# A change to a kernel

A Trainium2 kernel in Tile. Each change is traced through the code before it is run; then its result is given, and at the end why.

## The inputs

From the reference program:

~~~python
D_MODEL = 1024
BATCH = 1
SEQ = 512
DEPTH = 2
N_A_LAYERS = DEPTH // 2
N_B_LAYERS = DEPTH - N_A_LAYERS
CONV_WIDTH = 31
HEAD_DIM = 64
N_HEADS = D_MODEL // HEAD_DIM
N_KV_HEADS = N_HEADS // 4
GROUP = N_HEADS // N_KV_HEADS
WINDOW = 128
BLOCK = 128
N_BUCKETS = 32
MAX_DISTANCE = 128
D_FF = -(-8 * D_MODEL // (3 * 256)) * 256
EPS = 1e-6
NEG_INF = -1e30
kernel_name = "yoco_conformer_swa_sink_hybrid"
_drawn_inputs = setup_inputs
def setup_inputs(seed: int = 0) -> dict:
    key = jax.random.key(seed)
    ks = jax.random.split(key, 24)
    f32 = jnp.float32
    D, HD, KVD = D_MODEL, N_HEADS * HEAD_DIM, N_KV_HEADS * HEAD_DIM
    nrm = lambda k, shape, scale: jax.random.normal(k, shape, f32) * scale
    gain = lambda k, shape: 1.0 + 0.05 * jax.random.normal(k, shape, f32)
    return {
        "x": jax.random.normal(ks[0], (BATCH, SEQ, D), f32),
        "norm_mix": gain(ks[1], (DEPTH, D)),
        "norm_ffn": gain(ks[2], (DEPTH, D)),
        "conv_w_pw1": nrm(ks[3], (N_A_LAYERS, D, 2 * D), D ** -0.5),
        "conv_b_pw1": nrm(ks[4], (N_A_LAYERS, 2 * D), 0.02),
        "conv_w_dw": nrm(ks[5], (N_A_LAYERS, CONV_WIDTH, D), CONV_WIDTH ** -0.5),
        "conv_b_dw": nrm(ks[6], (N_A_LAYERS, D), 0.02),
        "conv_ln_g": gain(ks[7], (N_A_LAYERS, D)),
        "conv_ln_b": nrm(ks[8], (N_A_LAYERS, D), 0.02),
        "conv_w_pw2": nrm(ks[9], (N_A_LAYERS, D, D), D ** -0.5),
        "conv_b_pw2": nrm(ks[10], (N_A_LAYERS, D), 0.02),
        "norm_kv": gain(ks[11], (D,)),
        "w_kv": nrm(ks[12], (D, 2 * KVD), D ** -0.5),
        "w_q": nrm(ks[13], (N_B_LAYERS, D, HD), D ** -0.5),
        "w_o": nrm(ks[14], (N_B_LAYERS, HD, D), HD ** -0.5),
        "sinks": nrm(ks[15], (N_B_LAYERS, N_HEADS), 0.5),
        "rel_bias": nrm(ks[16], (N_BUCKETS, N_HEADS), 0.5),
        "ffn_w_up": nrm(ks[17], (DEPTH, D, 2 * D_FF), D ** -0.5),
        "ffn_w_down": nrm(ks[18], (DEPTH, D_FF, D), D_FF ** -0.5),
        "norm_final": gain(ks[19], (D,)),
    }
def setup_inputs(seed=0):
    import zlib
    import numpy as np
    out = dict(_drawn_inputs(seed))
    spreads = {}
    factors = {'conv_b_pw1': 3.659, 'conv_ln_b': 4.162, 'norm_kv': 4.739, 'sinks': 8.0}
    for name, (base, spread) in spreads.items():
        noise = np.random.default_rng([zlib.crc32(name.encode()), seed]).standard_normal(out[name].shape)
        drawn = base * np.exp(spread * noise) if base else spread * noise
        out[name] = __import__('jax').numpy.asarray(drawn.astype(out[name].dtype))
    for name, factor in factors.items():
        out[name] = (out[name] * factor).astype(out[name].dtype)
    return out
~~~

## The kernel

This version passes the check below. Parts that the changes do not touch are left out, as marked.

~~~python
from contextlib import ExitStack, nullcontext
import numpy as np
import concourse.bass as bass
import concourse.tile as tile
from concourse import mybir
from concourse.masks import make_identity
from concourse._compat import with_exitstack
F32 = mybir.dt.float32
F32R = mybir.dt.float32r
AF = mybir.ActivationFunctionType
ALU = mybir.AluOpType
PSUM = bass.MemoryType.PSUM
DRAM = bass.MemoryType.DRAM
P = 128
D = 1024
S = 512
FF = 2816
KT = D // P
FT = FF // P
TAPS = 31
PAD = TAPS - 1
NH = 16
HD = 64
NBLK = S // P
BAND = 2 * P
NBUCKET = 32
EPS = 1e-6
NEG = -1e30
N_WARM = 9
HALVES0 = ((0, 2), (2, 5), (5, 8), (8, 11))
HALVES1 = ((0, 3), (3, 6), (6, 9))
PLAIN = (2, 2)
LAST = (9, 11)
N_DOWN = 3
D_ORDER = (0, 1, 3, 2, 4, 5, 6)
KV_ORDER = (0, 1, 4, 5, 2, 3, 6, 7)
ROUNDS = (3, 4, 3, 4, 3, 4, 4, 5)
N_DIAG = (0, 0, 0, 0, 0, 0, 0, 4)
N_DVE = (9, 8, 9, 8, 9, 8, 8, 4)
ROUND_COLS = [4 * sum(ROUNDS[:ct]) for ct in range(KT + 1)]
Q_HEADS = [g * 8 + s * 4 + j for g in range(2) for j in range(4) for s in range(2)]
HEAD_COLS = np.concatenate([np.arange(h * HD, (h + 1) * HD) for h in Q_HEADS])
PARAM_COLS = {}
# ... lines 44 to 48 left out
NPARAM = _c
def chunk_plan():
    plan = []
    def pw1():
        plan.extend(("pw1", ct, half) for ct in range(KT) for half in range(2))
    def pw2():
        for g in range(2):
            for kp in range(KT // 2):
                plan.append(("pw2", kp, g))
    def ups(layer, lo, hi):
        for pair in range(lo, hi):
            if pair >= PLAIN[layer]:
                plan.extend(("prod", layer, pair, j) for j in range(7))
                continue
            for half in range(2):
                for which in range(2):
                    plan.append(("up", layer, pair, half, which))
    def ffn(layer, lo, hi):
        ups(layer, lo, hi)
        if lo:
            plan.extend(("dprod", layer, (lo, ms), j) for ms in range(2) for j in D_ORDER)
            return
        for g in range(2):
            for kp in range(lo, hi):
                plan.append(("down", layer, kp, g))
    pw1()
    pw2()
    for part in HALVES0:
        ffn(0, *part)
    for half in range(2):
        for part in range(2):
            plan.append(("kv", part, half))
    for quarter in range(4):
        for half in range(2):
            plan.append(("q", half, quarter))
    for part in range(2):
# ... lines 85 to 87 left out
    for part in HALVES1:
# ... lines 89 to 94 left out
PLAN = chunk_plan()
CHUNKS = [c for c in dict.fromkeys(PLAN) if "prod" not in c[0]]
# ... lines 97 to 100 left out
CHUNK_AT = {c: i for i, c in enumerate(CHUNKS)}
# ... lines 102 to 128 left out
def lay_rounds(w):
    taps = w["conv_w_dw"][0].reshape(TAPS, KT, 4, 32)
    t = np.empty((4, 32, ROUND_COLS[-1]), np.float32)
    for ct, r in enumerate(ROUNDS):
        j = TAPS - N_DIAG[ct] - 4 * r
        part = taps[j:j + 4 * r, ct].reshape(r, 4, 4, 32)
        t[:, :, ROUND_COLS[ct]:ROUND_COLS[ct + 1]] = part.transpose(1, 3, 2, 0).reshape(4, 32, 4 * r)
    return t.reshape(P, -1)
def lay_params(w):
    vecs = {
        "mix0": w["norm_mix"][0], "mix1": w["norm_mix"][1],
        "ffn0": w["norm_ffn"][0], "ffn1": w["norm_ffn"][1],
        "b1": w["conv_b_pw1"][0], "bdw": w["conv_b_dw"][0],
        "lng": w["conv_ln_g"][0], "lnb": w["conv_ln_b"][0],
        "b2": w["conv_b_pw2"][0], "kv": w["norm_kv"], "fin": w["norm_final"],
    }
    return np.concatenate([vecs[n].reshape(-1, P) for n in PARAM_COLS]).T.copy()
def band_onehot():
    dist = np.arange(128)
    half = NBUCKET // 2
    ratio = np.log(np.maximum(dist, 1).astype(np.float32) / half) / np.float32(np.log(128 / half))
    large = np.minimum(half + (ratio * (NBUCKET - half)).astype(np.int32), NBUCKET - 1)
    bucket = np.where(dist < half, dist, large)
    t = np.zeros((NBUCKET + 1, 3 * P), np.float32)
    t[NBUCKET, :] = 1.0
    for j in range(128, 256):
        t[NBUCKET, j] = 0.0
        t[bucket[255 - j], j] = 1.0
    return t
@with_exitstack
def hybrid_trunk(ctx: ExitStack, tc: tile.TileContext, xT, W, prm_in, wdw_in, rnd_in, sinks, relb, onehot, fin, out):
    nc = tc.nc
    cpool = ctx.enter_context(tc.tile_pool(name="const", bufs=1))
    quads = ctx.enter_context(tc.tile_pool(name="quads", bufs=11))
    wpool = ctx.enter_context(tc.tile_pool(name="wts", bufs=5))
    tmp = ctx.enter_context(tc.tile_pool(name="tmp", bufs=5))
    small = ctx.enter_context(tc.tile_pool(name="small", bufs=4))
    ps = ctx.enter_context(tc.tile_pool(name="ps", bufs=8, space=PSUM))
    dpool = ctx.enter_context(tc.tile_pool(name="dram", bufs=1, space=DRAM))
    ctr = [0]
    def uid(s):
        ctr[0] += 1
        return f"{s}{ctr[0]}"
    def bank():
        return ps.tile([P, 512], F32, tag="bank", name=uid("bank"))
    def quad(dt=F32R):
        return quads.tile([P, 4, 512], dt, tag="quad", name=uid("quad"))
    def temp():
        return tmp.tile([P, 512], F32, tag="tmp", name=uid("tmp"))
    def f32(ap):
        return ap.bitcast(F32)
# ... lines 180 to 187 left out
    def width(i):
        return N_DOWN * 256 if PLAN[i][0] == "dprod" else 1024
    def load_block(i):
        kind, layer, key, j = PLAN[i]
        if j == 0:
            four[kind, layer, key] = str_pool[0].tile([P, 3, 1024], F32, tag="blocks", name=uid("blocks"))
        if j < 2:
            w = width(i)
            def part(half, which):
                return W[CHUNK_AT[{"prod": "up", "dprod": "dn"}[kind], layer, key, half, which]][:, 0:w]
            f = four[kind, layer, key]
            r = four[kind, layer, key, j] = wpool.tile([P, 1024], F32, tag="raw", name=uid("raw"), bufs=4)
# ... lines 200 to 219 left out
    def load(upto):
        while stream["dma"] < min(len(PLAN), upto):
# ... lines 222 to 239 left out
            r = wpool.tile([P, 1024], F32, tag="raw", name=uid("raw"), bufs=4)
# ... lines 241 to 243 left out
    def advance():
        u = stream["use"]
        load(u + dma_ahead[0])
        while stream["split"] < min(len(PLAN), u + SPLIT_AHEAD, split_limit[0]):
            i = stream["split"]
            if i >= stream["dma"]:
                return
            split_chunk(i)
    def split_chunk(i):
        r = block(i) if "prod" in PLAN[i][0] else raws.pop(i)
        w = width(i)
        stream["split"] = i + 1
        hi = wpool.tile([P, 1024], F32R, tag="whi", name=uid("whi"))[:, 0:w]
        lo = wpool.tile([P, 1024], F32R, tag="wlo", name=uid("wlo"))[:, 0:w]
        with ExitStack() as hold:
            for ins in held[0]:
                hold.enter_context(tc.issue_after(ins))
            done = (nc.scalar.copy(hi, r).ins, lo_engine[0].tensor_sub(lo, r, f32(hi)).ins)
        splits[i] = (hi, lo)
        return done
    class Turn:
        last = None
        def __call__(self, op, *args, **kw):
            with tc.issue_after(self.last) if self.last is not None else nullcontext():
                self.last = op(*args, **kw).ins
    jobs, background, rate, seen = [], [], [0], [0]
    def job(gen, *points):
        jobs.append([gen, points, 0])
    def due_at(points, g):
        for (g0, n0), (g1, n1) in zip(points, points[1:]):
            if g <= g1:
                return n0 + (n1 - n0) * (g - g0) / (g1 - g0)
        return 1 << 30
    def pace():
        g = seen[0] = seen[0] + 1
        for j in list(jobs):
            while j[2] < due_at(j[1], g):
                j[2] += 1
                if next(j[0], "end") == "end":
                    jobs.remove(j)
                    break
    def tick(n):
        while n > 0 and background:
            if next(background[0], "end") == "end":
                background.pop(0)
            else:
                n -= 1
    def flush():
        for j in jobs:
            for _ in j[0]:
                pass
        jobs.clear()
        tick(1 << 30)
# ... lines 297 to 311 left out
    def in_turn(*args, **kw):
        with tc.issue_after(turn[0]) if turn[0] is not None else nullcontext():
            turn[0] = nc.tensor.matmul(*args, **kw).ins
    def mm3_in_turn(out, w, x, start, stop):
        in_turn(out, w[0], x[0], start=start, stop=False)
        in_turn(out, w[0], x[1], start=False, stop=False)
        in_turn(out, w[1], x[0], start=False, stop=stop)
    def mm3(out, w, x, start, stop, **kw):
        nc.tensor.matmul(out, w[0], x[0], start=start, stop=False, **kw)
        nc.tensor.matmul(out, w[0], x[1], start=False, stop=False, **kw)
        nc.tensor.matmul(out, w[1], x[0], start=False, stop=stop, **kw)
    class Act:
        def __init__(self, n):
            self.q = [tuple(quad() for _ in range(2)) for _ in range(-(-n // 4))]
        def __getitem__(self, i):
            a, b = self.q[i // 4]
            return a[:, i % 4, :], b[:, i % 4, :]
    HALF = (slice(0, 256), slice(256, 512))
    hT = cpool.tile([P, KT, S], F32, tag="h", name="h")
    h = [hT[:, i, :] for i in range(KT)]
    prm = cpool.tile([P, NPARAM], F32, tag="prm", name="prm")
    conv_stage = ExitStack()
    cv = conv_stage.enter_context(tc.tile_pool(name="conv", bufs=2))
    wdw = cv.tile([P, KT, TAPS], F32, tag="wdw", name="wdw", bufs=1)
    nc.scalar.dma_start(prm, prm_in)
    warm = small.tile([P, 4], F32, tag="warm", name="warm")
# ... lines 338 to 340 left out
    for i in range(2):
        early.append(tuple(wpool.tile([P, 1024], dt, tag=tag, name=uid(tag), **kw) for dt, tag, kw in
                           ((F32, "raw", dict(bufs=4)), (F32R, "whi", {}), (F32R, "wlo", {}))))
    rnd = cv.tile([P, ROUND_COLS[-1]], F32, tag="rnd", name="rnd", bufs=1)
    nc.scalar.dma_start(early[0][0][:, 0:256], W[0][:, 0:256])
    nc.scalar.dma_start(rnd, rnd_in)
    def load_x(a, b):
        nc.sync.dma_start(hT[:, a:b, :], xT[a:b].rearrange("k p s -> p k s"))
# ... lines 349 to 358 left out
    ones_c = cpool.tile([P, 1], F32, tag="ones_c", name="ones_c")
    nc.gpsimd.memset(ones_c, 1.0)
    ones_m = cpool.tile([P, P], F32, tag="ones_m", name="ones_m")
# ... lines 362 to 365 left out
    ident = cpool.tile([P, P], F32, tag="ident", name="ident")
    make_identity(nc, ident)
    eye = cpool.tile([P, 32], F32, tag="eye", name="eye")
# ... lines 369 to 371 left out
    mhalf = cpool.tile([P, 4], F32, tag="mhalf", name="mhalf")
    nc.gpsimd.memset(mhalf, -0.5)
    def col(name, i):
        c = PARAM_COLS[name] + i
        return prm[:, c:c + 1]
    class Rms:
        def __init__(self, bc, matmul=None):
            self.acc = {}
            self.bc = bc
            self.stage = 0
            self.matmul = matmul or nc.tensor.matmul
        def add(self, t, eng=nc.gpsimd, own=False):
            sq = temp()
            if own:
                eng.tensor_mul(sq, t, t)
            else:
                nc.scalar.square(sq, t)
            if eng in self.acc:
                eng.tensor_add(sq, self.acc[eng], sq)
            self.acc[eng] = sq
        def step1(self):
            if self.stage:
                return
            self.stage = 1
            st = bank()
            parts = [(i, a) for a in self.acc.values() for i in range(NBLK)]
            for n, (i, a) in enumerate(parts):
                self.matmul(st[:, i:i + 1], a[:, i * P:(i + 1) * P], ones_c, start=n == 0, stop=n == len(parts) - 1)
            ms = small.tile([P, 4], F32, tag="ms", name=uid("ms"))
            self.had = nc.vector.tensor_scalar(ms, st[:, 0:4], 1.0 / D, EPS, op0=ALU.mult, op1=ALU.add).ins
            self.rs = small.tile([P, 4], F32, tag="rs", name=uid("rs"))
            nc.gpsimd.tensor_tensor(self.rs, ms, mhalf, op=ALU.pow)
        def step2(self):
            self.step1()
            if self.stage != 2:
                self.stage = 2
                nc.scalar.copy(self.bc, spread(self.rs, self.matmul))
            return self.bc
    def spread(cols, matmul):
        pb = bank()
        for n in range(NBLK):
            matmul(pb[:, n * P:(n + 1) * P], cols[:, n:n + 1].to_broadcast([P, P]), ident, start=n == 0,
                   stop=n == NBLK - 1, skip_group_check=True)
        return pb
    def new_bc():
        return tmp.tile([P, 512], F32, tag="rsbc", name=uid("rsbc"), bufs=1)
    def split_scaled(dst, src, g):
        return (nc.scalar.mul(dst[0], src, g).ins,
                nc.vector.scalar_tensor_tensor(dst[1], src, g, f32(dst[0]), op0=ALU.mult, op1=ALU.subtract).ins)
    def split(dst, src):
        nc.scalar.copy(dst[0], src)
        nc.vector.tensor_sub(dst[1], src, f32(dst[0]))
    def cut(pair, tok):
        return pair[0][:, tok], pair[1][:, tok]
    def down_group(keys, act_of, begun=None):
        banks = begun or [bank() for _ in range(4)]
        last = len(keys) - 1
        for ci, (key, kts) in enumerate(keys):
# ... lines 430 to 435 left out
            for k, m in order:
                sl = slice(m * P, (m + 1) * P)
                w, x = (whi[:, k, sl], wlo[:, k, sl]), act_of(kts + k)
                mm3(banks[m], w, x, ci == 0 and k == 0, ci == last and k == 1, skip_group_check=begun is not None)
        return banks
    def ffn_part(layer, part, xg, rms=None, on_h=None, right=None):
        lo, hi = (HALVES0, HALVES1)[layer][part]
        if lo:
            down_prod(layer, lo, ffn_prod(layer, lo, hi, xg, Rights()), on_h)
# ... lines 445 to 447 left out
        if hi > plain:
            flush()
            hids.append(ffn_prod(layer, plain, hi, right))
        hid = [t for pairs, n in zip(hids, (plain - lo, hi - plain)) for t in (pairs[i] for i in range(2 * n))]
        for g in range(2):
# ... lines 453 to 458 left out
    def halves(t):
        return t.rearrange("p (m s) -> p m s", m=2)
    class Rights:
        SLOT = (0, 1, 2, 4, 5, 3, 6)
        def __init__(self):
            self.hi, self.lo = [], []
        def add(self):
            for t in (self.hi, self.lo):
                if len(t) < N_DOWN - 1:
                    q = quads.tile([P, 8, 256], F32R, tag="quad", name=uid("quad"))
                else:
                    q = hid_pool[0].tile([P, 8, 256], F32R, tag="hid", name=uid("hid"))
                t.append(q)
        def put(self, slot, src):
            n = src.shape[1]
            split(tuple(t[-1][:, slot:slot + n, :] for t in (self.hi, self.lo)), src)
        def finish(self, b1, b2):
            self.add()
            t = halves(temp())
            nc.vector.tensor_sub(t[:, 0], b1[:, 0], b2[:, 0])
            nc.vector.tensor_sub(t[:, 1], b2[:, 1], b2[:, 0])
            self.put(0, b1)
            nc.vector.scalar_tensor_tensor(b2[:, 0], t[:, 0], -1.0, b2[:, 1], op0=ALU.mult, op1=ALU.subtract)
            self.put(2, b2)
            self.put(4, t)
            nc.vector.scalar_tensor_tensor(b1[:, 1], b2[:, 0], -1.0, b1[:, 1], op0=ALU.mult, op1=ALU.subtract)
            self.put(6, b1[:, 1:2])
        def factor(self, j, k):
            return tuple(t[k][:, self.SLOT[j], :] for t in (self.hi, self.lo))
    def down_prod(layer, lo, hid, on_h):
        last = N_DOWN - 1
        for ms in range(2):
            a, b, c = (bank() for _ in range(3))
            def rows(half, tok):
                return hT[:, 4 * half + 2 * ms:4 * half + 2 * ms + 2, tok]
            def add(half, tok, src, op=ALU.add):
                t = rows(half, tok)
                nc.vector.tensor_tensor(t, t, src.rearrange("p (m s) -> p m s", m=2), op=op)
            def product(j, w, dst, ks, first, stop):
                order = [(k, m) for m in range(2) for k in ks] if len(ks) > 1 else [(k, m) for k in ks for m in range(2)]
                for n, (k, m) in enumerate(order):
                    sl = slice(m * P, (m + 1) * P)
                    mm3(dst[:, m * 256:(m + 1) * 256], (w[0][:, k, sl], w[1][:, k, sl]), hid.factor(j, k),
                        first and n == 0, stop and n == len(order) - 1, skip_group_check=True)
            def whole(j, dst, first, stop):
                product(j, get("dprod", layer, (lo, ms), j), dst, range(N_DOWN), first, stop)
# ... lines 505 to 525 left out
    def ffn_up(layer, lo, hi, xg, rms):
        hid = Act(2 * (hi - lo))
        def evac(pair, banks):
            rs_bc = rms.step2()
            for m in range(2):
                t1, t2 = temp(), temp()
                nc.vector.tensor_mul(t1, banks[m], rs_bc)
                nc.scalar.activation(t1, t1, AF.Silu)
                nc.vector.tensor_mul(t2, banks[2 + m], rs_bc)
                nc.gpsimd.tensor_mul(t2, t1, t2)
                split(hid[2 * (pair - lo) + m], t2)
        for pair in range(lo, hi):
            banks = [bank() for _ in range(4)]
            for half in range(2):
                for which in range(2):
# ... lines 541 to 544 left out
                    for k, m in order:
                        sl = slice(m * P, (m + 1) * P)
                        mm3(banks[which * 2 + m], (whi[:, k, sl], wlo[:, k, sl]), xg[half * 4 + k],
                            half == 0 and k == 0, half == 1 and k == 3)
# ... lines 549 to 552 left out
    def right_factors(row, x, tiles):
        b = [[t[:, n] for n in range(2)] for t in tiles]
        t3 = tiles[0][:, 2]
        def parts(j, src, sign=1):
            hi, lo = quad_of(j)
            if sign > 0:
                nc.scalar.copy(hi, src)
                nc.vector.tensor_sub(lo, src, f32(hi))
            else:
                nc.scalar.mul(hi, src, -1.0)
                nc.vector.scalar_tensor_tensor(lo, src, -1.0, f32(hi), op0=ALU.mult, op1=ALU.subtract)
        def quad_of(j):
            q = quads.tile([P, 2, 4, 256], F32R, tag="quad", name=uid("quad"))
            x[j] = q
            return tuple(q[:, n].rearrange("p k s -> p (k s)") for n in range(2))
        def rows(half):
            for k in range(4):
                i = half * 4 + k
                dst = tiles[half][:, 0:2].rearrange("p j (k s) -> p j k s", k=4)[:, :, k, :]
                row(i, dst)
                if k % 2:
                    yield
# ... lines 575 to 596 left out
    def ffn_prod(layer, lo, hi, xs, rights=None):
        hid = Act(2 * (hi - lo)) if rights is None else rights
        for pair in range(lo, hi):
            a, b, c = (bank() for _ in range(3))
            g1, g2 = temp(), temp()
            def hidden(u, g, tok):
                nc.vector.scalar_tensor_tensor(g, u, -1.0, g, op0=ALU.mult, op1=ALU.mult)
                if rights is not None:
                    return
                i = 2 * (pair - lo)
                split(tuple(q[:, i % 4:i % 4 + 2, tok] for q in hid.q[i // 4]), halves(g))
            def product(j, dst, first, last):
                whi, wlo = get("prod", layer, pair, j)
                x = xs[j]
                for n, (k, m) in enumerate((k, m) for m in range(2) for k in range(4)):
                    sl = slice(m * P, (m + 1) * P)
                    mm3(dst[:, m * 256:(m + 1) * 256], (whi[:, k, sl], wlo[:, k, sl]), (x[:, 0, k, :], x[:, 1, k, :]),
                        first and n == 0, last and n == 7, skip_group_check=True)
            def copied(src):
                t = temp()
                nc.scalar.copy(t, src)
                return t
            product(0, a, True, False)
            nc.scalar.copy(g1, a)
            product(1, b, True, True)
            nc.vector.tensor_add(g1, b, g1)
            nc.scalar.activation(g1, g1, AF.Silu)
            product(2, a, False, False)
            nc.scalar.copy(g2, a)
            product(3, c, True, False)
            t3 = copied(c)
# ... lines 628 to 639 left out
        def __init__(self, gains, eng=nc.gpsimd):
            self.gains, self.eng = gains, eng
            self.x, self.rms = None, None
        def on_h(self, i):
            g = self.gains[0]
            if self.x is None:
                self.x = {g: Act(KT)}
                self.rms = Rms(new_bc())
            self.split = split_scaled(self.x[g][i], h[i], col(g, i))
            self.rms.add(h[i], self.eng)
        def later(self):
            for g in self.gains[1:]:
                self.x[g] = Act(KT)
                for i in KV_ORDER:
                    with tc.issue_after(self.split[0]), tc.issue_after(self.split[1]):
                        split_scaled(self.x[g][i], h[i], col(g, i))
                    yield
    def four_by(dt=F32):
        return [q[:, i, :] for q in (quad(dt), quad(dt)) for i in range(4)]
    with conv_stage:
        sk = cpool.tile([P, NH], F32, tag="sk", name="sk")
        fd = dpool.tile([16, NH, 3 * P], F32, tag="fd", name="fd")
        f1 = dpool.tile([1, NH * 3 * P], F32, tag="f1", name="f1")
        def table_in():
            nonlocal oh, lhs
            t = temp()
            oh, lhs = t[0:NBUCKET + 1, 0:3 * P], t[0:NBUCKET + 1, 3 * P:3 * P + NH]
            nc.sync.dma_start(sk, sinks.to_broadcast([P, NH]))
            nc.sync.dma_start(lhs[0:NBUCKET, :], relb)
            nc.sync.dma_start(oh, onehot)
            nc.gpsimd.memset(lhs[NBUCKET:NBUCKET + 1, :], NEG)
        oh = lhs = None
        def table():
            pf = bank()
            fs = temp()[0:NH, 0:3 * P]
            nc.tensor.matmul(pf[0:NH, 0:3 * P], lhs, oh, start=True, stop=True)
            nc.scalar.mul(fs, pf[0:NH, 0:3 * P], -1.0)
            nc.scalar.mul(sk, sk, -1.0)
            nc.sync.dma_start(f1.rearrange("o (h k) -> (o h) k", h=NH), fs)
# ... lines 679 to 688 left out
        tables = [quads.tile([P, 64, 32], F32, tag="quad", name=uid("tables")) for _ in range(2)]
        sel3 = cv.tile([P, 3], F32, tag="sel", name="sel", bufs=1)
# ... lines 691 to 694 left out
        def next_of(kind, tiles):
            used[kind] += 1
            return tiles[used[kind] % len(tiles)]
# ... lines 698 to 702 left out
        def round_weights(cts, after=None):
            for ct in cts:
                at, n = ROUND_COLS[ct], 4 * ROUNDS[ct]
                with tc.issue_after(after) if after is not None else nullcontext():
                    after = nc.vector.tensor_mul(weights_of[ct], eye.unsqueeze(1).to_broadcast([P, n, 32]),
                                                 rnd[:, at:at + n].unsqueeze(2).to_broadcast([P, n, 32])).ins
            return after
        for k in range(KT):
# ... lines 711 to 713 left out
            for i, a, b in {0: ((0, 0, 256),), 1: ((0, 256, 512),), 2: ((0, 512, 1024),),
                            4: ((1, 0, 256),), 5: ((1, 256, 512),), 6: ((1, 512, 1024),)}.get(k, ()):
                r, hi, lo = (t[:, a:b] for t in early[i])
                acts(nc.scalar.copy, hi, r)
                dves(nc.vector.tensor_sub, lo, r, f32(hi))
            if k in (1, 3):
# ... lines 720 to 738 left out
        class Conv:
            def __init__(self, ct):
                self.ct, self.r, self.nd = ct, ROUNDS[ct], N_DVE[ct]
                self.n_diag = N_DIAG[ct]
                self.j0 = TAPS - self.n_diag - 4 * self.r
            def tap(self, j):
                return wdw[:, self.ct, j:j + 1]
            def project(self, inside):
                ct = self.ct
                self.lin, self.gt = bank(), bank()
                for half in range(2):
# ... lines 750 to 753 left out
                    for n, (k, w) in enumerate(order):
                        sl = slice(w * P, (w + 1) * P)
                        mm3_in_turn((self.lin, self.gt)[w], (whi[:, k, sl], wlo[:, k, sl]), x[half * 4 + k],
                                    half + k == 0, half == 1 and k == 3)
                        inside(half, n)
            def gate(self):
                ct = self.ct
                rs_bc = rms0.step2()
                a = self.a = cv.tile([P, PAD + S], F32, tag="apad", name=uid("apad"), bufs=3)
                nc.gpsimd.memset(a[:, 0:PAD], 0.0)
                sig = temp()
                nc.vector.tensor_mul(sig, self.gt, rs_bc)
                gated = nc.scalar.activation(sig, sig, AF.Sigmoid, bias=col("b1", KT + ct)).ins
                nc.vector.tensor_mul(self.lin, self.lin, rs_bc)
                self.gated = nc.vector.scalar_tensor_tensor(a[:, PAD:], self.lin, col("b1", ct), sig, op0=ALU.add,
                                                            op1=ALU.mult).ins
                n = S + 4 * (self.r - 1)
                q = self.q = cv.tile([P, 4, S + 4 * (max(ROUNDS) - 1)], F32, tag="shifted", name=uid("shifted"), bufs=4)
                row = PAD + S
                ad = dpool.tile([P, row], F32, tag=uid("rows"), name=uid("rowsd"))
                copies(nc.sync.dma_start, ad, a)
                for s in range(4):
                    copies(nc.sync.dma_start, q[s * 32:(s + 1) * 32, :, 0:n],
                           bass.AP(tensor=ad.tensor, offset=ad.offset + self.j0 + s,
                                   ap=[[row, 32], [32 * row, 4], [1, n]]))
                for n in range(self.n_diag):
                    with tc.issue_after(gated):
                        nc.scalar.mul(diag[:, n, :], ident, self.tap(TAPS - self.n_diag + n))
            def begin(self):
                self.gate()
                self.products()
                self.taps()
            def diagonals(self):
                self.c = [bank()[:, 0:S // 2] for _ in HALF]
                for half, tok in enumerate(HALF):
                    for n in range(self.n_diag):
                        j = TAPS - self.n_diag + n
                        in_turn(self.c[half], diag[:, n, :], self.a[:, j + tok.start:j + tok.stop], start=n == 0, stop=False,
                                skip_group_check=True)
            def rounds(self, half=None):
                if not self.n_diag:
                    self.c = bank()
                tok, c = (slice(0, S), self.c) if half is None else (HALF[half], self.c[half])
                w = weights_of[self.ct]
                for n in range(self.r):
                    for g in range(4):
                        in_turn(c[g * 32:(g + 1) * 32, :], w[:, g * self.r + n, :],
                                self.q[:, g, 4 * n + tok.start:4 * n + tok.stop], start=n == 0 and not self.n_diag,
                                stop=n == self.r - 1 and not self.n_diag, skip_group_check=True)
            def join(self, half):
                in_turn(self.c[half], ident, y[self.ct][:, HALF[half]], start=False, stop=True, skip_group_check=True)
            def products(self):
                ct, acc = self.ct, None
                for j in range(self.nd, self.j0):
                    pr = next_of(0, slots)
                    src = self.a[:, j:j + S]
                    if acc is None:
                        nc.scalar.activation(pr, src, AF.Identity, scale=self.tap(j), bias=col("bdw", ct))
                        acc = pr
                        continue
                    nc.scalar.mul(pr, src, self.tap(j))
                    to = accs[ct % 4] if j == self.j0 - 1 else pr
                    nc.gpsimd.tensor_add(to, acc, pr)
                    acc = to
                self.acc = acc
            def taps(self):
                ct, nd, c = self.ct, self.nd, bank()
                for i in range(nd):
                    src, to = self.a[:, i:i + S], y[ct] if i == nd - 1 else c
                    if i == 0 and ct < 4:
                        tapped(nc.vector.tensor_scalar, to, src, self.tap(i), None, op0=ALU.mult)
                    else:
                        tapped(nc.vector.scalar_tensor_tensor, to, src, self.tap(i), c if i else shift,
                               op0=ALU.mult, op1=ALU.add)
                nc.gpsimd.tensor_add(y[ct], y[ct], self.acc)
            def last(self):
                ct = self.ct
                self.joined = nc.vector.tensor_add(y[ct], self.c, y[ct]).ins
                if ct == 3:
                    nc.gpsimd.tensor_add(y[ct], y[ct], shift)
        tapped = Turn()
        convs = [Conv(ct) for ct in range(KT)]
        st = [None]
        def shift_rows():
            b = bank()
            for e in range(2):
                in_turn(b, ones_m, y[e], start=e == 0, stop=e == 1)
            nc.scalar.mul(shift, b, -1.0 / 256)
            for t in y[0:2]:
                nc.vector.tensor_add(t, t, shift)
            nc.gpsimd.tensor_add(y[2], y[2], shift)
        def sums(*cts):
            if st[0] is None:
                st[0] = bank()
            src = []
            for i in cts:
                sq = next_of(1, sqs)
                nc.scalar.square(sq, y[i])
                src += [y[i], sq]
            for n, t in enumerate(src):
                in_turn(st[0][n * 32:(n + 1) * 32, :], ones32, t, start=cts[0] == 0, stop=cts[0] == KT - 2 - n // 2 * 2)
        def idle(cols):
            in_turn(bank()[:, 0:cols], ones_m, y[0][:, 0:cols], start=True, stop=True)
        def means(sc, half):
            b = bank()
            for e in range(2):
                n = 2 * half + e
                in_turn(b[:, 2 * e:2 * e + 2], sc[:, n * P:(n + 1) * P], sel, start=e == 0, stop=False)
            return b
        def last_sums(b, c, half):
            tok = HALF[half]
            halves_turn(nc.vector.tensor_copy, y[KT - 1][:, tok], c[half])
            sq = next_of(1, sqs)
            squared = nc.scalar.square(sq[:, tok], c[half]).ins
            for i, t in enumerate((y[KT - 1], sq)):
                for e in range(2):
                    n = 2 * half + e
                    in_turn(b[:, 2 * e + i:2 * e + i + 1], t[:, n * P:(n + 1) * P], inv_d, start=False,
                            stop=i == 1 and e == 1)
            if half == 0:
                with tc.issue_after(squared):
                    nc.scalar.activation(warm, warm, AF.Silu)
        halves_turn = Turn()
        def scales(b):
            dve = Turn()
            mv, m2, var, rr = (small.tile([P, 2], F32, tag=n, name=uid(n)) for n in ("mv", "m2", "var", "rr"))
            dve(nc.vector.tensor_copy, mv, b[:, 0:4:2])
            dve(nc.vector.tensor_mul, m2, mv, mv)
            dve(nc.vector.scalar_tensor_tensor, var, b[:, 1:4:2], EPS, m2, op0=ALU.add, op1=ALU.subtract)
            nc.gpsimd.tensor_tensor(rr, var, mhalf[:, 0:2], op=ALU.pow)
            return mv, rr
        def half_row(cols):
            pb = bank()[:, 0:BAND]
            for e in range(2):
                in_turn(pb[:, e * P:(e + 1) * P], cols[:, e:e + 1].to_broadcast([P, P]), ident, start=e == 0,
                        stop=e == 1, skip_group_check=True)
            return pb
        def inside(ct):
            def at(half, n):
# ... lines 893 to 898 left out
                    split_limit[0] = 2 * KT
                    held[0] = (convs[0].gated,)
                    held[0] = (split_chunk(5)[1],)
                    convs[0].products()
                    convs[0].taps()
                if half == 1 and n == 7 and ct == 2:
                    convs[0].rounds()
                    convs[0].last()
                if (half, n) == (1, 3) and 3 <= ct < KT - 2:
                    convs[ct - 2].rounds()
                    convs[ct - 2].last()
                if half == 1 and n == 7:
                    if ct == 3:
                        table()
                    if ct == 4:
                        shift_rows()
                    if ct in (5, 6):
                        sums(2 * ct - 10, 2 * ct - 9)
            return at
        table_in()
        for ct, c in enumerate(convs):
            c.project(inside(ct))
            if ct:
                c.begin()
        for c in convs[KT - 4:KT - 1]:
            c.rounds()
            c.last()
        split_limit[0] = 1 << 30
        held[0] = (tapped.last, convs[KT - 2].joined)
        advance()
        end = convs[KT - 1]
        end.diagonals()
        sums(KT - 4, KT - 3)
        sums(KT - 2)
        sc = temp()
        shifts = []
        for half in range(2):
            end.rounds(half)
            end.join(half)
            if half == 0:
                nc.scalar.copy(sc, st[0])
            else:
                shifts.append(tuple(half_row(v) for v in of_half))
            b = means(sc, half)
            last_sums(b, end.c, half)
            of_half = scales(b)
        z = Act(KT)
        dve, act, ts = Turn(), Turn(), [temp() for _ in range(KT)]
        def norm(i, half):
            t = ts[i][:, HALF[half]]
            dve(nc.vector.tensor_sub, t, y[i][:, HALF[half]], shifts[half][0])
            dve(nc.vector.tensor_mul, t, t, shifts[half][1])
        def silu(i, tok):
            t, ln = ts[i][:, tok], dict(scale=col("lng", i), bias=col("lnb", i))
            if i == 0:
                act(nc.scalar.activation, z[i][0][:, tok], t, AF.Silu, **ln)
                act(nc.scalar.activation, t, t, AF.Silu, **ln)
            else:
                act(nc.scalar.activation, t, t, AF.Silu, **ln)
                act(nc.scalar.copy, z[i][0][:, tok], t)
        def low(i, tok):
            dve(nc.vector.tensor_sub, z[i][1][:, tok], ts[i][:, tok], f32(z[i][0][:, tok]))
        def first_two(half):
            for i in range(2):
                norm(i, half)
                silu(i, HALF[half])
            for i in range(2):
                low(i, HALF[half])
        def step(k, half):
            tok = HALF[half]
            x = cut(z[k], tok)
            for m in range(4):
                for n, w in enumerate(first_w):
                    in_turn(begun[m][:, tok], w[:, k, m * P:(m + 1) * P], x[0], start=k == half == n == 0, stop=False,
                            skip_group_check=True)
            for m in range(4):
                in_turn(begun[m][:, tok], first_w[0][:, k, m * P:(m + 1) * P], x[1], start=False, stop=False,
                        skip_group_check=True)
        first_two(0)
        first_w = get("pw2", 0, 0)
        begun = [bank() for _ in range(4)]
        pm = half_row(of_half[0])
        step(0, 0)
        shifts.append((pm, half_row(of_half[1])))
        step(1, 0)
        first_two(1)
        step(0, 1)
        step(1, 1)
        for i in range(2, KT):
            for half in range(2):
                norm(i, half)
            silu(i, slice(0, S))
            if i > 2:
                low(i - 1, slice(0, S))
        low(KT - 1, slice(0, S))
    def pw2(z, begun, nxt):
        for g in range(2):
            banks = down_group([(("pw2", kp, g), 2 * kp) for kp in range(KT // 2)], lambda kt: z[kt], None if g else begun)
            for m in range(4):
                i = g * 4 + m
                nc.vector.scalar_tensor_tensor(h[i], banks[m], col("b2", i), h[i], op0=ALU.add, op1=ALU.add)
                nxt.on_h(i)
    attn = ExitStack()
    def open_blocks():
        blocks = ExitStack()
        str_pool[0] = blocks.enter_context(tc.tile_pool(name="blocks", bufs=2))
        hid_pool[0] = blocks.enter_context(tc.tile_pool(name="hid", bufs=2))
        dma_ahead[0] = 9
        return blocks
    def close_blocks(blocks):
        blocks.close()
        str_pool[0] = hid_pool[0] = None
        dma_ahead[0] = 6
    blocks = open_blocks()
    bias_rows = dpool.tile([P, NH, BAND], F32, tag="bias_rows", name="bias_rows")
    def lay_bias():
        yield
        with tc.issue_after(last_load[0]):
            nc.sync.dma_start(fd.rearrange("q h k -> q (h k)"), f1.to_broadcast([16, NH * 3 * P]))
        for p in range(0, P, 16):
            yield
            with tc.issue_after(last_load[0]):
                nc.sync.dma_start(bias_rows[p:p + 16, :, :],
                                  bass.AP(tensor=fd.tensor, offset=fd.offset + 127 - p,
                                          ap=[[NH * 3 * P - 1, 16], [3 * P, NH], [1, BAND]]))
    def read_bias():
        for a in range(0, NH, 4):
            yield
            with tc.issue_after(last_load[0]):
                nc.sync.dma_start(bias[:, a:a + 4, :], bias_rows[:, a:a + 4, :])
    def factors(gain, n, x, idle, tiles):
        for _ in range(idle):
            yield
        rs2 = n.rms.step2().rearrange("p (j s) -> p j s", j=2)
        def row(i, dst):
            nc.vector.scalar_tensor_tensor(dst, h[i].rearrange("p (j s) -> p j s", j=2), col(gain, i), rs2,
                                           op0=ALU.mult, op1=ALU.mult)
        yield from right_factors(row, x, tiles)
        factors_on[0] = False
    def ffn_parts(layer, parts, n, on_h=None):
# ... lines 1039 to 1041 left out
        tiles = [str_pool[0].tile([P, 3, 1024], F32, tag="blocks", name=uid("blocks")),
                 hid_pool[0].tile([P, 2, 1024], F32, tag="hid", name=uid("hid"))]
        block_until.append(-1)
        idle, rate[0] = ((4, 1.5), (6, 2))[layer]
        background.append(factors(gain, n, right, idle, tiles))
        ffn_part(layer, 0, n.x[gain], n.rms, right=right)
        flush()
        rate[0] = 0
        if not layer:
            job(lay_bias(), (seen[0] + 4, 0), (seen[0] + 84, 10))
        for part in range(1, parts):
            ffn_part(layer, part, right, None, on_h if part == parts - 1 else None)
        return right
    n0 = Next(("ffn0",))
    pw2(z, begun, n0)
    nxt = Next(("kv", "mix1"), nc.vector)
    if True:
        ffn_parts(0, 4, n0, nxt.on_h)
        close_blocks(blocks)
        bias = attn.enter_context(tc.tile_pool(name="table", bufs=1)).tile([P, NH, BAND], F32, tag="bias", name="bias")
        job(read_bias(), (seen[0] + 1, 0), (seen[0] + 4, 5))
        at = attn.enter_context(tc.tile_pool(name="attn", bufs=2))
        x, rms = nxt.x, nxt.rms
        background.append(nxt.later())
        rate[0] = 2
        xkv = x["kv"]
        kq = quads.tile([P, 2, 2, 512], F32R, tag="quad", name="kq")
        vq = quads.tile([P, 4, 2, 2, HD], F32, tag="quad", name=uid("vq"))
        kb = [bank() for _ in range(2)]
        vb = [bank() for _ in range(4)]
        for half in range(2):
            whi, wlo = get("kv", 0, half)
            for k in range(4):
                for m in range(2):
                    sl = slice(m * P, (m + 1) * P)
                    mm3(kb[m], (whi[:, k, sl], wlo[:, k, sl]), xkv[KV_ORDER[half * 4 + k]],
                        half == 0 and k == 0, half == 1 and k == 3)
# ... lines 1079 to 1081 left out
            for k in range(4):
                xh, xl = xkv[KV_ORDER[half * 4 + k]]
                for n in range(4):
                    ts = slice(n * P, (n + 1) * P)
                    mm3(vb[n][:, 0:256], (xh[:, ts], xl[:, ts]), (whi[:, k, :], wlo[:, k, :]),
                        half == 0 and k == 0, half == 1 and k == 3)
# ... lines 1088 to 1101 left out
        def query(gp, jp, on_step=None):
            qs[gp, jp] = None
            banks = [bank() for _ in range(2)]
            for half in range(2):
# ... lines 1106 to 1109 left out
                for n, (k, m) in enumerate(order):
                    sl = slice(m * P, (m + 1) * P)
                    mm3_in_turn(banks[m], (whi[:, k, sl], wlo[:, k, sl]), xq[half * 4 + k], half == 0 and k == 0, half == 1 and k == 3)
                    if half == 1 and k == 3:
# ... lines 1114 to 1120 left out
        class Unit:
            def __init__(self, gp, jp, n):
                self.gp, self.jp, self.n = gp, jp, n
                self.qt = slice(n * P, (n + 1) * P)
                self.k0 = max(n - 1, 0) * P
                self.nk = 1 if n == 0 else 2
                self.w = self.nk * P
            def scores(self, first):
                gp, jp, w = self.gp, self.jp, self.w
                rows = [slice(HD * g, HD * (g + 1)) for g in range(2)]
                heads = [gp * 8 + g * 4 + 2 * jp + e for g in range(2) for e in range(2)]
                sc = self.sc = at.tile([P, 4, 1 + BAND], F32, tag="sc", name=uid("sc"), bufs=4)
                sinks4 = sk.rearrange("p (a g j e) -> p a g j e", a=2, g=2, j=2)[:, gp, :, jp, :]
                nc.gpsimd.tensor_copy(sc[:, :, 0].rearrange("p (g e) -> p g e", g=2), sinks4)
                self.m4 = small.tile([P, 4], F32, tag="m4", name=uid("m4"))
                pbs = [bank().rearrange("p (a b) -> p a b", a=2) for _ in range(2)]
# ... lines 1137 to 1143 left out
                for u, hd in enumerate(heads):
                    nc.vector.tensor_tensor_reduce(
                        sc[:, u, 1:1 + w], pbs[u // 2][:, u % 2, 0:w], bias[:, hd, BAND - w:BAND],
                        op0=ALU.add, op1=ALU.min, scale=1.0, scalar=sk[:, hd:hd + 1],
                        accum_out=self.m4[:, u:u + 1])
            def softmax(self):
                sc, w = self.sc, self.w
                sm = small.tile([P, 4], F32, tag="sm", name=uid("sm"))
                for j in range(4):
                    nc.scalar.activation(sc[:, j, 0:1 + w], sc[:, j, 0:1 + w], AF.Exp, bias=self.m4[:, j:j + 1],
                                         scale=-1.0, accum_out=sm[:, j:j + 1])
                nc.vector.reciprocal(sm, sm)
                for j in range(4):
                    nc.gpsimd.tensor_scalar(sc[:, j, 1:1 + w], sc[:, j, 1:1 + w], sm[:, j:j + 1], 0.0,
                                            op0=ALU.mult, op1=ALU.add)
            def transposes(self):
                self.pts = []
                for kb_ in range(self.nk):
                    pt = bank()
                    for j in range(4):
                        in_turn(pt[:, j * P:(j + 1) * P], self.sc[:, j, 1 + kb_ * P:1 + (kb_ + 1) * P], ident,
                                is_transpose=True, start=True, stop=True)
                    pr = at.tile([P, 512], F32, tag="prt", name=uid("prt"), bufs=4)
                    (nc.vector.tensor_copy if kb_ else nc.scalar.copy)(pr, pt)
                    self.pts.append(pr)
            def values(self):
                gp, jp = self.gp, self.jp
# ... lines 1171 to 1179 left out
                src = po.rearrange("p (j q) -> p j q", j=2)
                nc.scalar.copy(hi, src)
                nc.vector.tensor_sub(lo, src, f32(hi))
        def pipeline():
# ... lines 1184 to 1198 left out
        def step():
            next(pipe, None)
        for gp, jp in ((0, 1), (1, 0), (1, 1)):
            query(gp, jp, step)
        nxt = Next(("ffn1",))
        for part in range(2):
            for g in range(2):
                chunks = [get("o", part * 2 + kp, g) for kp in range(2)]
                for ms in ((0, 1), (2, 3)):
                    banks = {m: bank() for m in ms}
                    order = [(kt, m) for kt in range(4) for m in ms]
                    for n, (kt, m) in enumerate(order):
                        sl = slice(m * P, (m + 1) * P)
                        o, k = os_[part, kt // 2], kt % 2
                        mm3_in_turn(banks[m], tuple(w[:, k, sl] for w in chunks[kt // 2]), (o[:, k, :], o[:, 2 + k, :]),
                                    kt == 0, kt == 3)
                        if part == 0 and n == 2:
                            step()
                    for m in ms:
                        i = g * 4 + m
                        nc.vector.tensor_add(h[i], banks[m], h[i])
                        if part == 1:
                            nxt.on_h(i)
    attn.close()
# ... lines 1223 to 1226 left out
    res = ctx.enter_context(tc.tile_pool(name="res", bufs=2))
    gain = res.tile([P, D], F32, tag="gain", name="gain", bufs=1)
    nc.sync.dma_start(gain, fin.to_broadcast([P, D]))
    chunks = {}
    class Block:
        def __init__(self, b):
            self.b, self.tok = b, slice(b * P, (b + 1) * P)
            self.banks = [bank(), bank()]
            self.ss = small.tile([P, 4], F32, tag="ss", name=uid("ss"))
            self.hg = []
            for i in range(KT):
                c = (i % 4) * P
                nc.tensor.matmul(self.banks[i // 4][:, c:c + P], h[i][:, self.tok], ident, is_transpose=True,
                                 start=i % 4 == 0, stop=False)
        def down(self, kp, g):
            if (kp, g) not in chunks:
                chunks[kp, g] = get("down", 1, kp, g)
            whi, wlo = chunks[kp, g]
            for k in range(2):
                a = cut(hid[2 * (kp - LAST[0]) + k], self.tok)
                for n, (x, w) in enumerate(((a[0], whi), (a[0], wlo), (a[1], whi))):
                    nc.tensor.matmul(self.banks[g], x, w[:, k, :], start=False, stop=kp == LAST[1] - 1 and k == 1 and n == 2)
        def half(self, g):
            ss, b = self.ss, self.banks[g]
            sq = res.tile([P, 512], F32, tag="sq", name=uid("sq"))
# ... lines 1252 to 1254 left out
            else:
                nc.vector.scalar_tensor_tensor(ss[:, 3:4], ss[:, 1:2], 1.0 / D, ss[:, 2:3], op0=ALU.mult, op1=ALU.add)
                rs = small.tile([P, 1], F32, tag="rs1", name=uid("rs1"))
                nc.gpsimd.tensor_tensor(rs, ss[:, 3:4], mhalf[:, 0:1], op=ALU.pow)
                self.rs = rs
            t = res.tile([P, 512], F32, tag="hg", name=uid("hg"), bufs=5)
            nc.vector.tensor_mul(t, b, gain[:, g * 512:(g + 1) * 512])
            self.hg.append(t)
        def out(self, w):
            for c in range(0, 512, w):
                for g, t in enumerate(self.hg):
                    t = t[:, c:c + w]
                    if g:
                        nc.vector.tensor_scalar(t, t, self.rs[:, 0:1], None, op0=ALU.mult)
                    else:
                        nc.scalar.mul(t, t, self.rs[:, 0:1])
                    (nc.sync if g else nc.scalar).dma_start(out[self.tok, g * 512 + c:g * 512 + c + w], t)
# ... lines 1272 to 1288 left out
def kernel(**inputs):
# ... lines 1290 to 1305 left out
    args = [nc.dram_tensor(n, a.shape, mybir.dt.from_np(a.dtype), kind="ExternalInput").ap()
            for n, a in arrays.items()]
    args.append(nc.dram_tensor("out_0_dram", (S, D), F32, kind="ExternalOutput").ap())
# ... lines 1309 to 1313 left out
~~~

## The check

Each version is built for the chip and then run in the instruction-level simulator with its race detector on. The run must end, and the outputs must be finite and agree with the reference within bounds. A version can fail by a data race, a semaphore race, a deadlock, NaN or inf, wrong values, a read of memory that it has not written, or a refusal by the build. The simulator fills memory that was never written with NaN and refuses most reads of bytes that still belong to an earlier tile. Tile gives a tile its slot at its first write; tiles of one tag take their slots in the order in which the code first writes them, while other ready work may be reordered; a deadlock over slots is found when the kernel is built.

## Change 1, to the kernel above

~~~diff
--- before.py
+++ after.py
@@ -790,12 +790,12 @@
                         j = TAPS - self.n_diag + n
                         in_turn(self.c[half], diag[:, n, :], self.a[:, j + tok.start:j + tok.stop], start=n == 0, stop=False,
                                 skip_group_check=True)
-            def rounds(self, half=None):
+            def rounds(self, half=None, part=slice(None)):
                 if not self.n_diag:
                     self.c = bank()
                 tok, c = (slice(0, S), self.c) if half is None else (HALF[half], self.c[half])
                 w = weights_of[self.ct]
-                for n in range(self.r):
+                for n in range(self.r)[part]:
                     for g in range(4):
                         in_turn(c[g * 32:(g + 1) * 32, :], w[:, g * self.r + n, :],
                                 self.q[:, g, 4 * n + tok.start:4 * n + tok.stop], start=n == 0 and not self.n_diag,
@@ -932,16 +932,19 @@
         sums(KT - 2)
         sc = temp()
         shifts = []
-        for half in range(2):
-            end.rounds(half)
-            end.join(half)
-            if half == 0:
-                nc.scalar.copy(sc, st[0])
-            else:
-                shifts.append(tuple(half_row(v) for v in of_half))
-            b = means(sc, half)
-            last_sums(b, end.c, half)
-            of_half = scales(b)
+        end.rounds(0)
+        end.join(0)
+        nc.scalar.copy(sc, st[0])
+        end.rounds(1, slice(0, 2))
+        b = means(sc, 0)
+        last_sums(b, end.c[0], 0)
+        of_half = scales(b)
+        end.rounds(1, slice(2, None))
+        end.join(1)
+        shifts.append(tuple(half_row(v) for v in of_half))
+        b = means(sc, 1)
+        last_sums(b, end.c[1], 1)
+        of_half = scales(b)
         z = Act(KT)
         dve, act, ts = Turn(), Turn(), [temp() for _ in range(KT)]
         def norm(i, half):
~~~

### Trace

1. The diff, in order.
 - `def rounds(self, half=None, part=slice(None))` adds a parameter; `for n in range(self.r)[part]` restricts the round index. It touches the `c` bank(s), `weights_of[ct]`, `self.q`.
 - The loop over `half` is unrolled: rounds(0), join(0), copy of `st[0]` to `sc`, rounds(1, 0:2), means(sc,0), last_sums(c[0]), scales, rounds(1, 2:), join(1), half_row of `of_half`, means(sc,1), last_sums(c[1]), scales. It touches PSUM tag `bank` (8 slots), `small` tags mv, m2, var, rr, and `shifts`.

2. Do the other callers of `rounds` still behave? `convs[0].rounds()` and the others give `part=slice(None)`, so `range(self.r)[:]` is the full range. `if not self.n_diag: self.c = bank()` applies to ct 0..6; for ct 7 `N_DIAG[7]=4`, so the split calls allocate nothing and do not replace `self.c`. Closed.

3. Is each round of half 1 executed once? `ROUNDS[7]=5`, so `self.r=5`. `range(5)[0:2]` is 0,1 and `range(5)[2:None]` is 2,3,4. Weight index `g*5+n` keeps the full `self.r`. For half 1, `q[:, g, 4n+256:4n+512]` reaches 16+512=528 at n=4; q was loaded with `n = S + 4*(5-1) = 528`. The union is the former set, in the former order.

4. Flags of the accumulation. `start=n == 0 and not self.n_diag` is False for every round since n_diag is 4; `stop` is likewise False. The groups were opened by `diagonals` with `start=n == 0` and closed by `join` with `stop=True`. Banks: `self.c = [bank()[:, 0:S // 2] for _ in HALF]`, two separate tiles, each padded to one bank. The PSUM page says `first_mm` clears bits over the whole bank by quadrant; between rounds(1,0:2) and rounds(1,2:) the matmuls go to `means`'s new bank `b`, with `start=e == 0`. Can that bank be c[1]'s? Two live tiles do not share a slot; c[1] is read later by join(1) and last_sums, so its release comes after. No bit of c[1] is cleared in between.

5. Inside `means(sc, 0)` with `last_sums`: the first matmul e=0 has start, e=1 has start False, columns 2e..2e+2; then last_sums adds with start False onto columns 2e+i. The change leaves this order unaltered, and nothing else writes `b`. `stop=i==1 and e==1` ends it as before.

6. Does moving half_row after rounds(1, 2:) and join(1) alter what it reads? Before: in the second pass, rounds(1), join(1), then `shifts.append(tuple(half_row(v) for v in of_half))`, with `of_half` from the first pass's scales. After: the same position, before `of_half = scales(b)` is reassigned. So shifts[0] comes from half 0. `first_two(0)` uses `shifts[0]`, and `shifts[1]` is appended after step(0,0) from the second `of_half`. The mapping holds.

7. Is `b` consumed before it is rebound? `last_sums(b, end.c[0], 0)` and `scales(b)` trace immediately; the second `b = means(sc, 1)` comes after. The arguments match: `last_sums(b, c, half)` formerly received `end.c` and indexed `c[half]`. Now it is called with `end.c[0]`, and the function body still reads `y[KT - 1][:, tok], c[half]`. What does `c[half]` mean then?

8. Check against the body: the diff has no hunk in `last_sums`. It reads
 `halves_turn(nc.vector.tensor_copy, y[KT - 1][:, tok], c[half])` and `nc.scalar.square(sq[:, tok], c[half])`. In the diagonals, `self.c` elements are `bank()[:, 0:S // 2]`, access patterns of shape [128, 256]. With `c = end.c[0]`, half=0, `c[half]` is `c[0]`: an integer index on the partition dimension, giving partition 0's row of 256 elements, not the [128,256] block. With `end.c[1]`, half=1, it is partition 1's row.

9. What does the builder do with a row of that kind? The language describes `tile[0, :]` as "First row", NumPy-like, so `c[0]` is of shape [256], one dimension. The destination `y[KT - 1][:, tok]` is a slice with `tok = slice(0,256)`, shape [128, 256]. The copy thus pairs an output of 128 partitions x 256 with an input of 256 elements. Would it broadcast? Elsewhere the code broadcasts explicitly: `cols[:, e:e + 1].to_broadcast([P, P])`, `eye.unsqueeze(1).to_broadcast(...)`. Output 32768 elements against input 256: the shapes disagree. The SBUF page says an engine operand takes its partitions from dim 0 and the instruction carries one active channel count, so a 256-element first dimension cannot be matched with 128 channels either. A refusal by a shape check at trace time is the natural outcome.

10. Could it instead pass into the simulator? If integer indexing kept a [1,256] shape, the input has one partition against 128 output partitions; the single `num_active_channels` count does not allow that pair. Were it run unchecked with 128 channels from partition 0 it would be the right block for half 0, but half 1 would start at partition 1 and overrun 127 lanes, which is no legal operand. Every reading ends against the shape or partition rule, except a silent broadcast, which would yield wrong values.

11. Remaining places. PSUM pressure: live at the middle are st[0], c[0], c[1], b: four of eight, with possibly earlier banks done. half_row adds two. Nothing added allocates. `sc` is written by `nc.scalar.copy(sc, st[0])` before `means(sc, 0)`; `sums` closed st[0] before it. ScalarE reading st[0] while TensorE works in c[1] concerns different banks. The in-turn PE order keeps rounds(1, 0:2) ahead of the means; semaphores come from Tile. Nothing faulty there.

12. Weighing. The reorder itself is sound: rounds covered once, flags unchanged, halves mapped properly. The argument of `last_sums` is indexed twice, `end.c[0]` at the call and `c[half]` in the body, so a [256]-shaped row meets a [128, 256] destination in `tensor_copy`. It is met on every schedule, at tracing. Forecast: the build refuses the kernel on operand shapes; wrong values through a silent broadcast is the lesser alternative.

Verdict before the run: the build refuses it (chance of passing: 3 in 100).

### Result

The version was refused by the build.

~~~text
AssertionError: tensor_copy partition size mismatch: AP[0] has 128 partitions, AP[1] has 256 partitions
  line 1313, in kernel: hybrid_trunk(tc, *args)
  line 940, in hybrid_trunk: last_sums(b, end.c[0], 0)
  line 865, in last_sums: halves_turn(nc.vector.tensor_copy, y[KT - 1][:, tok], c[half])
  line 268, in __call__: self.last = op(*args, **kw).ins
~~~

## Trying a fix

Steps 8 and 9 found this: `last_sums` indexes `c[half]` although the call already passes `end.c[0]`. AP[0], with 128 partitions, is `y[KT - 1][:, tok]`; AP[1]'s 256 is the free length of the row `c[0]`. The call with `end.c[1]` has the same slip, so both must pass `end.c`.

~~~diff
--- before.py
+++ after.py
@@ -938,5 +938,5 @@
         end.rounds(1, slice(0, 2))
         b = means(sc, 0)
-        last_sums(b, end.c[0], 0)
+        last_sums(b, end.c, 0)
         of_half = scales(b)
         end.rounds(1, slice(2, None))
@@ -944,5 +944,5 @@
         shifts.append(tuple(half_row(v) for v in of_half))
         b = means(sc, 1)
-        last_sums(b, end.c[1], 1)
+        last_sums(b, end.c, 1)
         of_half = scales(b)
         z = Act(KT)
~~~

With `end.c` passed, `c[half]` is again the [128, 256] view of that half's bank, for both the copy and the square. The rounds of half 1 remain split into 0, 1 and 2, 3, 4, each issued once, with no start flag and a separate bank. The bank allocations keep their number and order: `means`, two `half_row`, `means`. The remaining risk is an ordering cycle through the `in_turn` chain, but each waited producer precedes its reader, so passing is likely. Chance of passing: 88 in 100.

The patched version passed the check.

The run confirms that passing `end.c` in both calls cures the fault: each half is picked once, in the body of `last_sums`, and the values agree with the reference. The patch adds no order and gives up nothing; rounds 0 and 1 of half 1 still stand before `means(sc, 0)`. The half 1 call was not tested alone, and the patched version was not run on a chip.

## Why change 1 failed

The rule, taken from the message, is that the operands of `tensor_copy` must agree in partition size. The SBUF page of the Trainium skill likewise takes an operand's partitions from dim 0 alone. Before the change the half was picked once: the loop passed the whole list `end.c`, and only the body of `last_sums` indexed it.

On a chip. The build refuses this version, so no program exists and nothing reaches a chip.

The trace in hindsight. The forecast before the first run was right. Steps 7 to 9 decided it: the double index, the row of one dimension, and the refusal at the `tensor_copy` of half 0. The refusal settles the doubt in steps 9 and 10 between a broadcast and a refusal.

Step 10's supposition that the index keeps a [1, 256] shape does not hold: the message counts the row's 256 elements as partitions. Its "overrun 127 lanes" is false in any case, since 128 channels from partition 1 would pass the last partition by one.

Step 4 is false in saying that c[1] is "read later by join(1)": c[1] is the output of that matmul, which accumulates into it. The conclusion that the tile stays live still holds.

Step 11's "Nothing added allocates" holds, since both calls of `means`, `half_row` and `scales` were there before. The patched version keeps the split rounds and passes, which bears out the reorder that steps 3 to 6 found sound.

To carry over. When a loop is unrolled and a call's list argument becomes an indexed element, read the callee's body to see whether it indexes that argument again. A single integer index on a two-dimensional access pattern takes a partition row and leaves the free size as dim 0.
